# A change to a kernel

A Trainium2 kernel in raw Bass. Each change is traced through the code before it is run; then its result is given, and at the end why.

## The inputs

From the reference program:

~~~python
D_MODEL = 2048
BATCH = 1
SEQ = 256
DEPTH = 1
EPS = 1e-6
N_BRANCH = 3
BRANCH_WIDTH = D_MODEL // 4
SGU_GROUPS = 8
SGU_GROUP_DIM = BRANCH_WIDTH // SGU_GROUPS
SGU_CHUNK = 128
MOBA_HEADS = 8
MOBA_HEAD_DIM = BRANCH_WIDTH // MOBA_HEADS
MOBA_BLOCK = 256
MOBA_TOPK = 3
MOBA_QBLOCK = 64
POOL_WINDOWS = (2, 4, 8, 16)
POOL_GROUPS = 4
POOL_GROUP_DIM = BRANCH_WIDTH // POOL_GROUPS
IN_SPLIT_POINTS = tuple(BRANCH_WIDTH * i for i in range(1, 7))
IN_WIDTH = 6 * BRANCH_WIDTH + N_BRANCH * D_MODEL
D_FF = 11 * D_MODEL // 4
CONV_WIDTH = 3
N_MOD = 6
_first_inputs = first_inputs
_narrow_inputs = first_inputs
N_META = 16
MLA_HEADS = 16
Q_LORA = 512
KV_LORA = 512
QK_NOPE = 128
QK_ROPE = 64
V_HEAD = 128
ROPE_THETA = 10000.0
Q_BLOCK = 128
SSM_WIDTH = 1024
SSM_GROUP = 16
SSM_GROUPS = SSM_WIDTH // SSM_GROUP
SSM_STATE = 64
DT_MIN = 1e-3
DT_MAX = 1e-1
N_BRANCH_2 = 2
D_FF_2 = -(-8 * D_MODEL // (3 * 256)) * 256
OFF_Q = Q_LORA
OFF_KV = OFF_Q + KV_LORA
def setup_inputs(seed=0):
    out = dict(first_inputs(seed))
    for name, value in second_inputs(seed + 1).items():
        if name != "x":
            out[name + "_2"] = value
    return out
def setup_inputs(seed=0):
    import zlib
    import numpy as np
    out = dict(_drawn_inputs(seed))
    spreads = {}
    factors = {'meta_tokens_2': 8.0,
     'norm_mix_2': 8.0,
     'w_in_2': 4.114,
     'norm_q_2': 8.0,
     'w_q_up_2': 8.0,
     'norm_kv_2': 8.0,
     'w_kv_up_2': 7.282,
     'w_attn_proj_2': 7.275,
     'ssm_lambda_re_2': 64.0,
     'ssm_lambda_im_2': 64.0,
     'ssm_log_step_2': 64.0,
     'ssm_b_re_2': 64.0,
     'ssm_b_im_2': 64.0,
     'ssm_c_re_2': 64.0,
     'ssm_c_im_2': 64.0,
     'ssm_d_2': 5.05,
     'w_glu_val_2': 4.436,
     'w_glu_gate_2': 8.0,
     'w_out_2': 3.797,
     'norm_ffn_2': 64.0,
     'norm_final_2': 7.662}
    for name, (base, spread) in spreads.items():
        noise = np.random.default_rng([zlib.crc32(name.encode()), seed]).standard_normal(out[name].shape)
        drawn = base * np.exp(spread * noise) if base else spread * noise
        out[name] = __import__('jax').numpy.asarray(drawn.astype(out[name].dtype))
    for name, factor in factors.items():
        out[name] = (out[name] * factor).astype(out[name].dtype)
    return out
~~~

## The kernel

This version passes the check below. Parts that the changes do not touch are left out, as marked.

~~~python
from contextlib import ExitStack, contextmanager
import numpy as np
import concourse.bass as bass
from concourse import mybir
F32 = mybir.dt.float32
F32R = mybir.dt.float32r
ALU = mybir.AluOpType
ACT = mybir.ActivationFunctionType
AX = mybir.AxisListType
P = 128
D = 2048
KD = D // P
S = 256
# ... lines 14 to 16 left out
C = 512
GK = 4
# ... lines 19 to 29 left out
SSM = 1024
KS = SSM // P
# ... lines 32 to 54 left out
G_IN1, G_MERGE, G_OUT1, G_UP, G_DOWN = 72, 12, 16, 88, 48
G_IN2, G_HEADS, G_PROJ, G_GLU, G_OUT2 = 48, 16, 16, 16, 16
N_GROUPS = G_IN1 + G_MERGE + G_OUT1 + G_UP + G_DOWN + G_IN2 + G_HEADS + G_PROJ + G_GLU + G_OUT2 + G_UP + G_DOWN
G_BEFORE_HEADS = G_IN1 + G_MERGE + G_OUT1 + G_UP + G_DOWN + G_IN2
N_FRONT = 2 * D // C * (KD // GK)
A_IN, A_OUT, A_UP = 36, 12, 16
class Tally:
# ... lines 62 to 69 left out
    def slot(self):
# ... lines 71 to 75 left out
    def early(self, n):
        return self.i is None and self.base + self.k < n
    def add(self, n=1):
        self.k += n
# ... lines 80 to 91 left out
        self.eng, self.sem, self.t = eng, sem, Tally()
# ... lines 93 to 96 left out
def block_program(nc, a, out):
    with ExitStack() as ctx:
        base = (nc.sbuf_base + 63) // 64 * 64
        K = 1024
        def at(name, shape, kb, dt=F32):
            size = int(np.prod(shape[1:])) * 4
            assert base + kb * K + size <= nc.sbuf_usable_end, (name, kb)
            return nc.alloc_sbuf_tensor_at(name, shape, dt, offset=base + int(kb * K))
        sems = {}
        def sem(name):
            if name not in sems:
# ... lines 108 to 115 stand in the diff
            t = at(name, shape, pos[0], dt)
            pos[0] += (int(np.prod(shape[1:])) * 4 + 31) // 32 * 32 / K
            return t
        ident = small("ident", [P, P])
        brow = small("bias_rows", [P, 2, C])
# ... lines 121 to 124 left out
        cond = small("cond", [P, KD])
# ... lines 126 to 133 left out
        ssmd = small("ssm_d", [P, KS])
        tril = small("tril", [P, P])
        U = 87.8125
        assert pos[0] <= U, pos
        def u(name, shape, kb, dt=F32):
            return at(name, shape, U + kb, dt)
# ... lines 140 to 146 left out
        X0 = 64 - U
# ... lines 148 to 213 left out
        ml = [u(f"local{j}", [P, 4, P], 92.25 + 2 * j) for j in range(2)]
# ... lines 215 to 217 left out
        ysn = u("ys_nat", [P, KS, CH4, OCH], 66)
        gbuf = [u(f"gate_back{j}", [P, TT, C], 74 + 4 * j) for j in range(2)]
        ysT = [u("ysT_hi", [P, KS, S], 32, F32R), u("ysT_lo", [P, KS, S], 40, F32R)]
        attf = u("att_cols", [P, KD, S], 32)
        qnT = [u("qnT0", [P, 2, S], 48), u("qnT1", [P, 2, S], 66)]
        qrt = u("q_rope_tmp", [P, S], 50)
        qrT = [u("qrT0", [P, S], 51), u("qrT1", [P, S], 68)]
        knT = [u("knT0", [P, 2, L], 52), u("knT1", [P, 2, L], 69)]
        vn2 = [u("v2_0", [P, 3, 2 * NOPE], 54.25), u("v2_1", [P, 3, 2 * NOPE], 71.25)]
# ... lines 227 to 233 stand in the diff
        m2 = u("m2", [P, TT, D], 98)
        rowM = u("rowM", [P, D], 48)
        junk2 = u("junk2", [P, D], 40)
# ... lines 237 to 239 left out
        acc = [ctx.enter_context(nc.psum_tensor(f"acc{i}", [P, 2, C], F32)) for i in range(2)]
        tp = [ctx.enter_context(nc.psum_tensor(f"tp{i}", [P, C], F32)) for i in range(2)]
        ms = [ctx.enter_context(nc.psum_tensor(f"ms{i}", [P, C], F32)) for i in range(2)]
        block = ctx.enter_context(nc.Block())
        raw_in = [sem(f"raw_in{i}") for i in range(4)]
        ada_used, hi_made, lo_made, pe_used = sem("ada_used"), sem("hi_made"), sem("lo_made"), sem("pe_used")
        ada_in = [sem("ada_in0"), sem("ada_in1")]
        mod_used, mod_acc, mod_sum = sem("mod_used"), sem("mod_acc"), sem("mod_sum")
        acc_free = sem("acc_free")
# ... lines 249 to 258 left out
        def bank(n):
            return acc[n % 2]
        @block.sync
        def _(sp):
            def load(slot, src):
                sp.dma_start(raw[:, slot].rearrange("p k c -> p (k c)"), src).then_inc(raw_in[slot], 16)
# ... lines 265 to 274 left out
                load(j, a["w_stream"][j])
            def load_ada(dst, slot, src):
                sp.dma_start(dst[slot][:].rearrange("p k c -> p (k c)"), src).then_inc(ada_in[slot], 16)
# ... lines 278 to 284 stand in the diff
                    sp.wait_ge(mod_used, r + 1)
                    load_ada(ada1, r % 2, a["ada_stream"][N_FRONT + r + 2])
                n = s // 4 - BRANCH - 1
                if s % 4 == 3 and n >= 0:
# ... lines 289 to 295 stand in the diff
                    sp.wait_ge(sem("g1_act"), n + 1)
                    sp.dma_start(a["g1_dram"][n], gs1[n % 2][:]).then_inc(g1_saved[n % 2], 16)
            for j in range(2):
# ... lines 299 to 305 stand in the diff
                    load_ada(ada2, s % 2, a["ada_stream"][N_FRONT + A_IN + s + 2])
# ... lines 307 to 316 stand in the diff
            a_up = N_FRONT + A_IN + A_OUT
            stream(g_up, g_up + 4)
            for j in range(2):
                load_ada(ada3, j, a["ada_stream"][a_up + j])
# ... lines 321 to 327 stand in the diff
            stream(g_up + 4 + 4 * (A_UP - 2), g_lat + 8)
            for s in range(8):
                one(g_lat + 8 + s)
# ... lines 331 to 340 left out
            for n in range(8):
                for s in range(4):
                    one(g_lat + 16 + 4 * n + s)
                sp.wait_ge(sem("g_act"), n + 1)
                sp.dma_start(a["g_dram"][n], gst[n % 2][:]).then_inc(sem("g_saved"), 16)
            def local(j):
                sp.wait_ge(sem("k_nat"), j + 1)
                sp.dma_start(a["k_dram"][j], knat[:]).then_inc(sem("k_out"), 16)
                sp.wait_ge(sem("k_out"), 16 * (j + 1))
                if j >= 2:
                    sp.wait_ge(sem("y_full"), j - 1)
                for k in range(CH4):
                    s0 = CH4 - 1 - k
                    w = (CH4 - s0) * 32
                    sp.dma_start(ml[j % 2][k * 32:(k + 1) * 32, :, s0 * 32:P],
                                 a["k_dram"][j].rearrange("(q c) w -> c q w", q=4)[:, :, 0:w]).then_inc(sem("ml_in"), 16)
            gh = G_BEFORE_HEADS
            one(gh)
            one(gh + 1)
            local(0)
            for j in range(KS):
                one(gh + 2 + 2 * j)
                one(gh + 3 + 2 * j)
                if j + 1 < KS:
                    local(j + 1)
            sp.wait_ge(sem("gelu"), 1)
            sp.wait_ge(sem("head_free"), 2 * KS)
            for t in range(CH4):
# ... lines 369 to 377 stand in the diff
                sp.wait_ge(sem("fin"), t + 1)
                sp.dma_start(out[0, t * P:(t + 1) * P], fin[:, t]).then_inc(sem("out"), 16)
            sp.wait_ge(sem("out"), 16 * TT)
        @block.gpsimd
        def _(pool):
# ... lines 383 to 385 left out
            def fetch(name, dst, src):
                pool.dma_start(dst, src).then_inc(sem("ld_" + name), 16)
# ... lines 388 to 426 left out
            for n in range(2, 4 * 3 + BRANCH):
                pool.wait_ge(acc_free, n - 1)
# ... lines 429 to 463 left out
            pool.wait_ge(pe_used, G_IN1 + G_MERGE + 4)
# ... lines 465 to 475 left out
            pool.wait_ge(pe_used, G_IN1 + G_MERGE + G_OUT1 + G_UP)
# ... lines 477 to 480 left out
            pool.wait_ge(pe_used, G_IN1 + G_MERGE + G_OUT1 + G_UP + G_DOWN)
# ... lines 482 to 487 left out
            pool.dma_start(a["x_dram"], x[:]).then_inc(sem("x_saved"), 16)
# ... lines 489 to 587 left out
            def table(j):
# ... lines 589 to 605 left out
                if j >= 2:
                    pool.wait_ge(sem("y_full"), j - 1)
# ... lines 608 to 612 left out
                halves(c5[b], 1, 5, ALU.subtract)
# ... lines 614 to 622 left out
            for j in range(KS):
                table(j)
            pool.wait_ge(sem("xs"), KS)
# ... lines 626 to 635 stand in the diff
            rsqrt_mean(D, [(P, 0, 2)])
            pool.wait_ge(pe_used, N_GROUPS - G_DOWN)
            fetch("rowF", rowF[:], bc(a["norm_final"]))
            rsqrt_chunks(8)
        @block.scalar
        def _(act):
            chain = Chain(act, sem("act_chain"))
            m, rounds, his = Tally(), Tally(), Tally()
            sc = nc.scalar
            def split():
# ... lines 646 to 654 stand in the diff
                sc.activation(dst, tp[rounds.slot % 2][:, 0:w], ACT.Copy).then_inc(tp_hi, 1)
                rounds.add()
            def turns_hi(dst, n):
                for k in range(n // 2):
                    turn_hi(dst[:, 2 * k:2 * k + 2, :].rearrange("p a b -> p (a b)"))
            def squares(src, junk, where, cs, more=False):
                for k, c in enumerate(cs):
                    ins = sc.activation(junk(k), src(k), ACT.Square, accum_out=ssq[:where, c:c + 1])
                    if k < len(cs) - 1 or more:
# ... lines 664 to 666 left out
            sc.activation(cond[:], cond[:], ACT.Silu).then_inc(sem("cond"), 1)
# ... lines 668 to 671 left out
            turns_hi(h1T[0], KD)
# ... lines 673 to 677 left out
            def gate(n):
                act.wait_ge(acc_free, BRANCH + n + 1)
                v = gs1[n % 2][:].rearrange("p t c -> p (t c)")
                sc.activation(v, v, ACT.Sigmoid).then_inc(sem("g1_act"), 1)
            def gelu(n):
                act.wait_ge(acc_free, n + 1)
                v = pg[:, n].rearrange("p t c -> p (t c)")
                sc.activation(v, v, ACT.Gelu_apprx_tanh).then_inc(sem("p_act"), 1)
            def copy_round(r, dst, w):
                act.wait_ge(tp_full, r + 1)
                sc.activation(dst, tp[r % 2][:, 0:w], ACT.Copy).then_inc(tp_free[r % 2], 1)
            def hi_round(r, dst):
                act.wait_ge(tp_full, r + 1)
                sc.activation(dst, tp[r % 2][:], ACT.Copy).then_inc(tp_hi, 1)
            def pool_out(r):
# ... lines 693 to 697 left out
                sc.activation(y3T[0][:, 2, 2 * r:2 * r + 2], yp[:, 2 * r:2 * r + 2], ACT.Copy).then_inc(sem("yp_hi"), 1)
# ... lines 699 to 723 left out
            def qk_copy(hp):
# ... lines 725 to 728 left out
                sc.activation(q[:, S:2 * S], tp[r % 2][:, S:2 * S], ACT.Copy).then_inc(tp_free[r % 2], 1)
            for hp in range(4):
# ... lines 731 to 741 left out
                sc.activation(y3T[0][:, 1, hp], ms[1][:, 0:S], ACT.Copy).then_inc(sem("y3_hi"), 1)
# ... lines 743 to 755 left out
            def chunk_squares(y, n, ready):
                act.wait_ge(acc_free, ready)
# ... lines 758 to 776 left out
            def up1(c, last=False):
                act.wait_ge(pe_used, upc.n * 4 + (G_IN1 + G_MERGE + G_OUT1 + 4))
# ... lines 779 to 788 left out
                sc.activation(zc[:, 0:2], zc[:, 0:2], ACT.Gelu_apprx_tanh).then_inc(sem("z_gelu"), 1)
# ... lines 790 to 792 left out
                sc.activation(hid[0][:, bass.ds(c * 2, 2), :], zc[:, 0:2], ACT.Copy).then_inc(sem("hid_hi"), 1)
# ... lines 794 to 819 left out
            sc.activation(krwh[:], krw[:], ACT.Copy).then_inc(sem("krw_hi"), 1)
# ... lines 821 to 839 left out
            sc.activation(scol[:, 7], scol[:, 7], ACT.Sin).then_inc(sem("trig"), 1)
            sc.activation(scol[:, 8], scol[:, 8], ACT.Sin).then_inc(sem("trig"), 1)
            def gates(n):
                for _ in range(4):
                    split()
                act.wait_ge(pe_used, G_BEFORE_HEADS - 32 + 4 * (n + 1))
# ... lines 846 to 849 left out
                act.sem_inc(acc_free, 1)
            for n in range(8):
                gates(n)
            def turn_copy(parts):
# ... lines 854 to 857 left out
                ins.then_inc(tp_free[rounds.slot % 2], 1)
                rounds.add()
            def q_copy(j):
                act.wait_ge(sem("qn_full"), j + 1)
                sc.activation(qnT[j % 2][:].rearrange("p h s -> p (h s)"), acc[0][:, 0], ACT.Copy).then_inc(sem("qn"), 1)
            def k_copy(j):
                act.wait_ge(sem("kn_full"), j + 1)
                sc.activation(knT[j % 2][:], acc[1][:, :, 0:L], ACT.Copy).then_inc(sem("kn"), 1)
            def v_copy(j):
                act.wait_ge(sem("v_full"), j + 1)
                sc.activation(vn2[j % 2][:, 0:2], acc[0][:, 0].rearrange("p (t d) -> p t d", t=2), ACT.Copy).then_inc(sem("vn"), 1)
# ... lines 869 to 871 left out
            def p_copy(n):
                w = (n % 2 + 1) * P
                turn_copy([(pT2[:, n % 2, 0:w], P, 0, w), (pT2[:META, n % 2, 2 * P:3 * P], META, 2 * P, 3 * P)])
            def unit_exp(n):
                exps(sc2, META + (n % 2 + 1) * P)
# ... lines 877 to 884 left out
            def head_copy(e):
                act.wait_ge(sem("head_out"), e + 1)
                sc.activation(attf[:, e], acc[0][:, 1, 0:S], ACT.Copy).then_inc(sem("head_free"), 1)
            def att_hi(p):
                act.wait_ge(sem("head_free"), 4 * (p + 1))
                sc.activation(attT[0][:, 4 * p:4 * p + 4], attf[:, 4 * p:4 * p + 4], ACT.Copy).then_inc(sem("att_hi"), 1)
            for j in range(KS):
                more = j + 1 < KS
                unit_exp(0)
                if j:
# ... lines 895 to 929 stand in the diff
            sc.activation(ysT[0][:].rearrange("p j (c t) -> p j c t", t=CH4), ysn[:].rearrange("p j t c -> p j c t"),
                          ACT.Copy).then_inc(sem("ys_hi"), 1)
            for _ in range(8):
                split()
            glu = Tally()
            with engine_loop(act, 2, (m, 8), (glu, 2)) as i:
                for j in range(2):
                    for _ in range(2):
                        split()
                    act.wait_ge(pe_used, m.n - 2)
                    sc.activation(gtmp[:, j], bank(0)[:], ACT.Sigmoid).then_inc(sem("glu_sig"), 1)
                    for _ in range(2):
                        split()
                    glu.add()
            turns_hi(mxT[0], KD)
            with engine_loop(act, 2, (m, 8)) as i:
                for _ in range(8):
# ... lines 947 to 951 left out
            def up2(c):
                for _ in range(4):
                    split()
                act.wait_ge(pe_used, m.n - 2)
                act.wait_ge(sem("hid_lo"), up2c.n + FC)
                sc.activation(zc[:, 0:2], bank(up2c.slot)[:, 0].rearrange("p (f s) -> p f s", s=S),
                              ACT.Silu).then_inc(sem("z_silu"), 1)
                act.wait_ge(sem("z_mul"), up2c.n + FC + 1)
                sc.activation(hid[0][:, bass.ds(c * 2, 2), :], zc[:, 0:2], ACT.Copy).then_inc(sem("hid_hi"), 1)
# ... lines 961 to 971 left out
        def _(dve):
            chain = Chain(dve, sem("dve_chain"))
            m, chunks, rounds, los, norms = Tally(), Tally(), Tally(), Tally(), Tally()
            v = nc.vector
# ... lines 976 to 982 stand in the diff
                    split()
                dve.wait_ge(pe_used, m.n - 2)
                b = bank(chunks.slot)
                chunks.add()
                return b
            def turn_lo(lo, hi, w=2 * S):
                dve.wait_ge(tp_hi, los.n + 1)
                v.tensor_tensor(lo, tp[rounds.slot % 2][:, 0:w], hi.bitcast(F32), ALU.subtract).then_inc(tp_free[rounds.slot % 2], 1)
# ... lines 991 to 996 left out
            def turn_copy(parts):
                dve.wait_ge(tp_full, rounds.n + 1)
                t = tp[rounds.slot % 2]
                for dst, np_, c0, c1 in parts:
                    ins = v.tensor_copy(dst, t[:np_, c0:c1])
                ins.then_inc(tp_free[rounds.slot % 2], 1)
# ... lines 1003 to 1044 left out
            def evac(c):
                n = c - BRANCH
                dve.wait_ge(pe_used, 4 * c + 4)
# ... lines 1048 to 1051 left out
                v.tensor_tensor(o, bank(c)[:], brow[:, c % 2:c % 2 + 1, :].to_broadcast([P, TT, C]), ALU.add).then_inc(acc_free, 1)
# ... lines 1053 to 1065 left out
            def lo_round(r, lo, hi):
                dve.wait_ge(tp_hi, los.n + 1)
                v.tensor_tensor(lo, tp[r % 2][:], hi.bitcast(F32), ALU.subtract).then_inc(tp_free[r % 2], 1)
# ... lines 1069 to 1075 left out
            def pool_lo(r):
                dve.wait_ge(sem("yp_hi"), r + 1)
                k = slice(2 * r, 2 * r + 2)
                v.tensor_tensor(y3T[1][:, 2, k], yp[:, k], y3T[0][:, 2, k].bitcast(F32), ALU.subtract).then_inc(sem("yp_lo"), 1)
# ... lines 1080 to 1124 left out
            def pair_lo(hp):
                dve.wait_ge(sem("y3_hi"), hp + 1)
                v.tensor_tensor(y3T[1][:, 1, hp], ms[1][:, 0:S], y3T[0][:, 1, hp].bitcast(F32), ALU.subtract).then_inc(sem("y3_lo"), 1)
# ... lines 1128 to 1163 left out
            for i in range(G_MERGE):
# ... lines 1165 to 1168 left out
                dve.wait_ge(pe_used, G_IN1 + i + 1)
                dve.wait_ge(sem(f"ld_g1_{br}"), 16 * (n + 1))
                o, b = cols(merged, n), bank(BRANCH + 12 + i)
                if br == 0:
                    chain(v.tensor_tensor(o, b[:], gb1[br][:], ALU.mult))
                    dve.sem_inc(acc_free, 1)
                    dve.sem_inc(sem("g1_used"), 1)
                else:
                    chain(v.tensor_tensor(mtmp[:], b[:], gb1[br][:], ALU.mult))
                    dve.sem_inc(acc_free, 1)
# ... lines 1179 to 1186 left out
            for n in range(4):
                for g in range(4):
# ... lines 1189 to 1200 left out
                    if n == 3 and g == 2:
                        dve.wait_ge(tp_full, rounds.n + 1)
                        chain(v.tensor_copy(modr2[0:D // P], tp[rounds.slot % 2][0:D // P, 0:P]))
                        dve.sem_inc(tp_free[rounds.slot % 2], 1)
# ... lines 1205 to 1207 left out
                v.tensor_copy(cols(y1, n), b[:]).then_inc(acc_free, 1)
            dve.wait_ge(acc_free, chunks.n)
# ... lines 1210 to 1226 left out
            def up1(c, last=False):
# ... lines 1228 to 1237 left out
                dve.sem_inc(acc_free, 1)
# ... lines 1239 to 1248 left out
                v.tensor_tensor(lo, zc[:, 0:2], hi.bitcast(F32), ALU.subtract).then_inc(sem("hid_lo"), 1)
# ... lines 1250 to 1267 left out
            dve.sem_inc(tp_free[rounds.slot % 2], 1)
# ... lines 1269 to 1275 left out
            with engine_loop(dve, 2, (m, 24), (chunks, 2)) as i:
                for j in range(2):
                    b = finish(12)
                    v.tensor_copy(y2[:, :, bass.ds((i * 2 + j) * C, C)], b[:]).then_inc(acc_free, 1)
            dve.wait_ge(acc_free, chunks.n)
# ... lines 1281 to 1289 left out
            v.tensor_tensor(krwl[:], krw[:], krwh[:].bitcast(F32), ALU.subtract).then_inc(sem("krw_lo"), 1)
# ... lines 1291 to 1313 left out
            dve.sem_inc(tp_free[rounds.slot % 2], 1)
# ... lines 1315 to 1317 left out
            dve.sem_inc(acc_free, 1)
# ... lines 1319 to 1322 left out
            dve.sem_inc(acc_free, 1)
# ... lines 1324 to 1333 left out
            for n in range(2):
# ... lines 1335 to 1338 left out
                dve.sem_inc(acc_free, 1)
# ... lines 1340 to 1394 left out
            def rotate_in(j):
# ... lines 1396 to 1403 left out
                dve.sem_inc(sem("s_rot"), 1)
# ... lines 1405 to 1412 left out
            def rotate_out(j):
                if j:
                    dve.wait_ge(sem("y_full"), j)
                cs_ = slice(MCH - 1, NCH - 1)
                zr, zi = (zz[:, r, :, cs_] for r in range(2))
                wr, wi = (W4[j % 2][:, r, :, cs_] for r in range(2))
                t0, t1 = (vt[:, r, :, 0:OCH] for r in range(2))
                tt(xx[:, 0], zr, wr, ALU.mult)
                tt(t0, zi, wi, ALU.mult)
                tt(xx[:, 1], zi, wr, ALU.mult)
                chain(tt(t1, zr, wi, ALU.mult))
                tt(xx[:, 0], xx[:, 0], t0, ALU.subtract)
                chain(tt(xx[:, 1], xx[:, 1], t1, ALU.add))
                dve.sem_inc(sem("xs"), 1)
            def q_rotate(j):
                dve.wait_ge(pe_used, G_BEFORE_HEADS + 2 * j + 1)
                v.tensor_tensor(qrt[:], acc[0][:, 1, S:2 * S], ropeT[1][:], ALU.mult)
                chain(v.tensor_tensor(qrT[j % 2][:], acc[0][:, 1, 0:S], ropeT[0][:], ALU.mult))
                v.tensor_tensor(qrT[j % 2][:], qrT[j % 2][:], qrt[:], ALU.add).then_inc(sem("q_rope"), 1)
            def meta_v(j):
                dve.wait_ge(pe_used, G_BEFORE_HEADS + 2 * j + 2)
                v.tensor_copy(vn2[j % 2][:META, 2], acc[0][:META, 1, 2 * P:4 * P]).then_inc(sem("vm"), 1)
            def local_nat(j):
# ... lines 1436 to 1438 left out
                chain(v.scalar_tensor_tensor(knat[:], eyek[:], ssmd[:, j:j + 1], tp[rounds.slot % 2][:, 0:P], ALU.mult, ALU.add))
                dve.sem_inc(tp_free[rounds.slot % 2], 1)
                dve.sem_inc(sem("k_nat"), 1)
                rounds.add(1)
            def unit(n):
                w = META + (n % 2 + 1) * P
                dve.wait_ge(sem("sc_full"), units.n + 1)
                softmax_in(sc2, w, ms[n % 2][:, 0:w], SCALE2, mask2[:, n % 2, 0:w])
            def scale(j, n):
                w, f = META + (n % 2 + 1) * P, n % 4
# ... lines 1449 to 1454 stand in the diff
            meta_v(0)
            rounds.add(2)
            local_nat(0)
            split()
            for j in range(KS):
# ... lines 1460 to 1493 stand in the diff
                                    ysT[0][:].rearrange("p j (c t) -> p j c t", t=CH4).bitcast(F32),
                                    ALU.subtract).then_inc(sem("ys_lo"), 1)
                dve.wait_ge(sem(f"ld_gate{n % 2}"), 16 * (n // 2 + 1))
                chain(tt(cols(mix2, n), b[:], gbuf[n % 2][:], ALU.mult))
                dve.sem_inc(acc_free, 1)
                dve.sem_inc(sem("g_used"), 1)
            for n in range(4):
                finish(2)
                dve.wait_ge(sem("glu_sig"), n + 1)
                dve.sem_inc(acc_free, 1)
                finish(2)
                j = n % 2
                chain(tt(gtmp[:, j], bank(1)[:], gtmp[:, j], ALU.mult))
                dve.sem_inc(acc_free, 1)
# ... lines 1508 to 1515 left out
            def add_to_x(times, groups):
                with engine_loop(dve, times, (m, 2 * groups), (chunks, 2)) as i:
                    for j in range(2):
                        b = finish(groups)
                        o = x[:, :, bass.ds((i * 2 + j) * C, C)]
                        tt(o, b[:], o, ALU.add).then_inc(acc_free, 1)
            dve.wait_ge(sem("ld_xre"), 16)
            add_to_x(2, 4)
            dve.wait_ge(acc_free, chunks.n)
# ... lines 1525 to 1532 left out
            with engine_loop(dve, FC // 2, (m, 8), (chunks, 2), (up2, 2), (chain.t, 2)) as i:
                for j in range(2):
# ... lines 1535 to 1537 left out
                    dve.sem_inc(acc_free, 1)
# ... lines 1539 to 1541 left out
                    v.tensor_tensor(lo, zc[:, 0:2], hi.bitcast(F32), ALU.subtract).then_inc(sem("hid_lo"), 1)
# ... lines 1543 to 1545 left out
            tt(cols(x, 2), b[:], cols(x, 2), ALU.add).then_inc(acc_free, 1)
            for _ in range(10):
                split()
            dve.wait_ge(pe_used, N_GROUPS)
            tt(cols(x, 3), bank(1)[:], cols(x, 3), ALU.add).then_inc(acc_free, 1)
            chunks.add()
            dve.wait_ge(acc_free, chunks.n)
# ... lines 1553 to 1557 left out
        def _(pe):
            m, chunks, rounds = Tally(), Tally(), Tally()
            mm, tr = nc.tensor.matmul, nc.tensor.transpose
            def begin_chunk():
                if not chunks.early(2):
                    pe.wait_ge(acc_free, chunks.n - 1)
                b = bank(chunks.slot)
                chunks.add()
# ... lines 1566 to 1572 stand in the diff
            def three(o, sh, sl, mh, ml, start, stop, share=False):
                mm(o, sl, mh, start=start, stop=False, skip_group_check=share)
                mm(o, sh, ml, start=False, stop=False, skip_group_check=share)
                return mm(o, sh, mh, start=False, stop=stop, skip_group_check=share)
            def rows_chunk(xT, tiles, groups, off=0, k0=0, meta=None, hidden=None):
                b = begin_chunk()
                k = 0
                kt = sum(groups)
                for n in groups:
# ... lines 1582 to 1584 left out
                    for t in range(tiles):
                        for q in range(n):
                            c0 = off + t * P
                            ins = three(b[:, t], xT[0][:, k0 + k + q, c0:c0 + P], xT[1][:, k0 + k + q, c0:c0 + P],
                                        whi[:, s, q], wlo[:, s, q], k + q == 0, k + q == kt - 1)
# ... lines 1590 to 1605 left out
            def turn(blocks):
                if not rounds.early(2):
                    pe.wait_ge(tp_free[rounds.slot % 2], rounds.on_bank(rounds.slot % 2))
# ... lines 1609 to 1644 left out
            def rows_group(b, xT, g):
                s = begin_group()
                for t in range(TT):
                    for q in range(GK):
                        k = g * GK + q
                        ins = three(b[:, t], xT[0][:, k, t * P:(t + 1) * P], xT[1][:, k, t * P:(t + 1) * P],
                                    whi[:, s, q], wlo[:, s, q], k == 0, k == KD - 1)
                end_group(ins)
# ... lines 1653 to 1719 left out
            pe.wait_ge(acc_free, Z_ + 1)
# ... lines 1721 to 1729 left out
            def qk_turn(hp):
                pe.wait_ge(acc_free, K_ + 1)
# ... lines 1732 to 1748 left out
            def pv1(hp, n):
                h, qt = divmod(n, 2)
                copied(R1[f"p{4 * hp + n}"])
                if n == 0:
                    if hp:
                        pe.wait_ge(sem("y3_lo"), hp)
                    else:
                        pe.wait_ge(sem("yp_hi"), 2)
                        pe.wait_ge(acc_free, VA_ + 1)
# ... lines 1758 to 1876 left out
            pe.wait_ge(acc_free, chunks.n - 1)
# ... lines 1878 to 1882 left out
            for k in range(4):
                c = slice(k * P, (k + 1) * P)
                turn([(kvlat[:META, 2, c], 0), (kvlat[:, 0, c], META), (kvlat[:, 1, c], META + P)])
            with engine_loop(pe, 4, (m, 8), (chunks, 2)) as i:
                for _ in range(2):
                    rows_chunk(nT, TT, [4] * 4, META)
            turned()
            def q_nope(j):
# ... lines 1891 to 1893 left out
                for h in range(2):
                    for q in range(GK):
                        ins = three(acc[0][:, 0, h * S:(h + 1) * S], whi[:, s, q, h * P:(h + 1) * P], wlo[:, s, q, h * P:(h + 1) * P],
                                    qlT[0][:, q], qlT[1][:, q], q == 0, q == GK - 1)
                ins.then_inc(sem("qn_full"), 1)
            def q_rope(j):
                s = m.slot % 2
                if j:
                    pe.wait_ge(sem("head_free"), 2 * (j - 1))
                    pe.wait_ge(sem("y_cp"), j - 1)
                for r in range(2):
                    for q in range(GK):
                        c0 = (2 + r) * P
                        ins = three(acc[0][:, 1, r * S:(r + 1) * S], whi[:, s, q, c0:c0 + P], wlo[:, s, q, c0:c0 + P],
                                    qlT[0][:, q], qlT[1][:, q], q == 0, q == GK - 1)
                end_group(ins)
            def k_nope(j):
                s = begin_group()
                if j:
                    pe.wait_ge(sem("s_rot"), j)
                for h in range(2):
                    for q in range(GK):
                        ins = three(acc[1][:, h, 0:L], whi[:, s, q, h * P:(h + 1) * P], wlo[:, s, q, h * P:(h + 1) * P],
# ... lines 1917 to 1923 stand in the diff
                        c0 = META + t * P
                        ins = three(acc[0][:, 0, t * S:(t + 1) * S], kvT[0][:, q, c0:c0 + P], kvT[1][:, q, c0:c0 + P],
# ... lines 1926 to 1932 stand in the diff
                for q in range(GK):
                    ins = three(acc[0][0:META, 1, 2 * P:4 * P], kvT[0][:, q, 0:META], kvT[1][:, q, 0:META],
                                whi[:, s, q, 2 * P:4 * P], wlo[:, s, q, 2 * P:4 * P], q == 0, q == GK - 1)
                end_group(ins)
            def b_turns(j):
                pe.wait_ge(sem("tab_made"), j + 1)
                for r in range(2):
                    turn([(bsrc[:, r, q], q * P) for q in range(4)])
                return rounds.n - 1
            def local(j):
                pe.wait_ge(tp_free[rounds.slot % 2], rounds.on_bank(rounds.slot % 2))
                k = tp[rounds.slot % 2]
                for q in range(4):
                    for r in range(2):
                        ins = mm(k[q * 32:(q + 1) * 32, 0:P], bsrc[:, r, q, 0:32], c5[j % 2][:, r, q, 0:P], start=r == 0, stop=r == 1)
                ins.then_inc(tp_full, 1)
                rounds.add()
            def scores(j, n):
                h, qt = divmod(n, 2)
                w = META + (qt + 1) * P
                bk = ms[n % 2]
                u_ = 4 * j + n
                if n == 0:
                    pe.wait_ge(sem("qn"), j + 1)
                    pe.wait_ge(sem("kn"), j + 1)
                    pe.wait_ge(sem("q_rope"), j + 1)
                if u_ >= 2:
                    pe.wait_ge(sem("max"), MAX0 + u_ - 1)
                mm(bk[:, 0:w], qnT[j % 2][:, h, qt * P:(qt + 1) * P], knT[j % 2][:, h, 0:w], start=True, stop=False)
                mm(bk[:, 0:w], qrT[j % 2][h * ROPE:(h + 1) * ROPE, qt * P:(qt + 1) * P],
                   krT[h * ROPE:(h + 1) * ROPE, 0:w], start=False, stop=True).then_inc(sem("sc_full"), 1)
# ... lines 1964 to 1989 left out
            def outputs(j):
                pe.wait_ge(sem("ml_in"), 64 * (j + 1))
                pe.wait_ge(sem("xs"), j + 1)
                for q in range(4):
                    o = acc[0][:, 1, q * OCH:(q + 1) * OCH]
# ... lines 1995 to 1997 left out
                ins.then_inc(sem("y_full"), 1)
            MAX0 = 16
            pe.wait_ge(acc_free, chunks.n)
# ... lines 2001 to 2004 left out
            v_rows(0)
            v_meta(0)
# ... lines 2007 to 2012 stand in the diff
                states(j, rb)
# ... lines 2014 to 2054 stand in the diff
                    rows_chunk(ysT, TT, [4] * 2)
            pe.wait_ge(sem("mix2"), 1)
            turns(mix2, KD)
            turned()
            with engine_loop(pe, 2, (m, 8), (chunks, 2)) as i:
                for _ in range(2):
                    rows_chunk(mxT, TT, [4] * 4)
            pe.wait_ge(sem("m2"), 1)
            turns(m2, KD)
# ... lines 2064 to 2066 left out
def kernel(**inputs):
# ... lines 2068 to 2071 left out
    def groups(w, tiles=None, width=C):
# ... lines 2073 to 2140 left out
    one = np.float32
# ... lines 2142 to 2168 left out
    aps = {k: nc.dram_tensor(k, v.shape, F32, kind="ExternalInput").ap() for k, v in feed.items()}
    aps["x_dram"] = nc.dram_tensor("x_dram", (P, TT, D), F32, kind="Internal").ap()
    aps["u_dram"] = nc.dram_tensor("u_dram", (P, KS, CH4, NCH), F32, kind="Internal").ap()
    aps["g_dram"] = nc.dram_tensor("g_dram", (8, P, TT, C), F32, kind="Internal").ap()
    aps["k_dram"] = nc.dram_tensor("k_dram", (KS, P, P), F32, kind="Internal").ap()
    aps["y_dram"] = nc.dram_tensor("y_dram", (P, KS, CH4, OCH), F32, kind="Internal").ap()
    aps["g1_dram"] = nc.dram_tensor("g1_dram", (12, P, TT, C), F32, kind="Internal").ap()
    aps["mod_dram"] = nc.dram_tensor("mod_dram", (NMOD - 2, D), F32, kind="Internal").ap()
# ... lines 2177 to 2180 left out
~~~

## The check

Each version is built for the chip and then run in the instruction-level simulator with its race detector on. The run must end, and the outputs must be finite and agree with the reference within bounds. A version can fail by a data race, a semaphore race, a deadlock, NaN or inf, wrong values, a read of memory that it has not written, or a refusal by the build. The simulator fills memory that was never written with NaN and refuses most reads of bytes that still belong to an earlier tile.

## Change 1, to the kernel above

~~~diff
--- before.py
+++ after.py
@@ -108,8 +108,8 @@
                 sems[name] = ctx.enter_context(nc.semaphore(name))
             return sems[name]
         raw = at("w_raw", [P, 4, GK, C], 0)
-        whi = at("w_hi", [P, 2, GK, C], 32, F32R)
-        wlo = at("w_lo", [P, 2, GK, C], 48, F32R)
+        whi = at("w_hi", [P, 4, GK, C], 32, F32R)
+        wlo = at("w_lo", [P, 4, GK, C], 0, F32R)
         x = at("x_res", [P, TT, D], 64)
         pos = [80.0]
         def small(name, shape, dt=F32):
@@ -227,7 +227,7 @@
         sc2 = u("scores2", [P, 2, L], 57.25)
         pT2 = u("probsT2", [P, 2, 3 * P], 59.5)
         ropeT = [u("rope_cos", [P, S], X0 + 14.75), u("rope_sin", [P, S], 118.25)]
-        attT = [u("attT_hi", [P, KD, S], 98, F32R), u("attT_lo", [P, KD, S], 8, F32R)]
+        attT = [u("attT_hi", [P, KD, S], 98, F32R), u("attT_lo", [P, KD, S], X0, F32R)]
         mix2 = u("mix2", [P, TT, D], 48)
         gtmp = u("glu_tmp", [P, 2, TT, C], 24)
         mxT = [u("mxT_hi", [P, KD, S], 66, F32R), u("mxT_lo", [P, KD, S], 82, F32R)]
@@ -278,7 +278,7 @@
             for j in range(2):
                 load_ada(ada1, j, a["ada_stream"][N_FRONT + j])
             for s in range(G_IN1):
-                sp.wait_ge(lo_made, s + 1)
+                sp.wait_ge(pe_used, s + 1)
                 load(s % 4, a["w_stream"][s + 4])
                 r = s // 2 - 1
                 if s % 2 == 0 and s and r + 2 < A_IN:
@@ -289,7 +289,7 @@
                     sp.wait_ge(sem("g1_act"), n + 1)
                     sp.dma_start(a["g1_dram"][n], gs1[n % 2][:]).then_inc(g1_saved[n % 2], 16)
             for s in range(G_MERGE):
-                sp.wait_ge(lo_made, G_IN1 + s + 1)
+                sp.wait_ge(pe_used, G_IN1 + s + 1)
                 load(s % 4, a["w_stream"][G_IN1 + s + 4])
                 if s == 3:
                     n = 4 * 3 - 1
@@ -299,7 +299,7 @@
                 load_ada(ada2, j, a["ada_stream"][N_FRONT + A_IN + j])
             for s in range(G_OUT1):
                 g_ = G_IN1 + G_MERGE + s
-                sp.wait_ge(lo_made, g_ + 1)
+                sp.wait_ge(pe_used, g_ + 1)
                 load(s % 4, a["w_stream"][g_ + 4])
                 if s + 2 < A_OUT:
                     sp.wait_ge(mod_used, A_IN + s + 1)
@@ -307,10 +307,10 @@
             def stream(g0, g1):
                 with sp.Fori(0, (g1 - g0) // 4) as i:
                     for j in range(4):
-                        sp.wait_ge(lo_made, i * 4 + (g0 + j + 1))
+                        sp.wait_ge(pe_used, i * 4 + (g0 + j + 1))
                         load(j, row(a["w_stream"], i * 4 + (g0 + j + 4)))
             def one(g_):
-                sp.wait_ge(lo_made, g_ + 1)
+                sp.wait_ge(pe_used, g_ + 1)
                 load(g_ % 4, a["w_stream"][g_ + 4])
             g_lat = G_BEFORE_HEADS - G_IN2
             g_up = G_IN1 + G_MERGE + G_OUT1
@@ -321,7 +321,7 @@
             with sp.Fori(0, A_UP // 2 - 1) as i:
                 for j in range(2):
                     for q in range(4):
-                        sp.wait_ge(lo_made, i * 8 + (g_up + 4 + 4 * j + q + 1))
+                        sp.wait_ge(pe_used, i * 8 + (g_up + 4 + 4 * j + q + 1))
                         load(q, row(a["w_stream"], i * 8 + (g_up + 8 + 4 * j + q)))
                     sp.wait_ge(mod_used, i * 2 + (A_IN + A_OUT + j + 1))
                     load_ada(ada3, j, row(a["ada_stream"], i * 2 + (a_up + 2 + j)))
@@ -369,9 +369,9 @@
                 for q in range(4):
                     sp.dma_start(a["y_dram"][q * 32:(q + 1) * 32, :, t],
                                  ys[t * 32:(t + 1) * 32].rearrange("p (j q) c -> p j q c", q=4)[:, :, q]).then_inc(sem("y_out"), 16)
+            one(gh + 18)
             sp.wait_ge(sem("y_out"), 256)
             sp.dma_start(ysn[:], a["y_dram"]).then_inc(sem("y_in"), 16)
-            one(gh + 18)
             one(gh + 19)
             stream(gh + 20, N_GROUPS - 4)
             for t in range(TT):
@@ -626,10 +626,12 @@
             pool.wait_ge(sem("y_full"), KS)
             pool.wait_ge(sem("head_free"), 2 * KS)
             pool.wait_ge(sem("g_saved"), 16 * 8)
-            fetch("xre", x[:], a["x_dram"])
             for n in range(8):
                 if n >= 2:
                     pool.wait_ge(sem("g_used"), n - 1)
+                if n == 4:
+                    pool.wait_ge(pe_used, G_BEFORE_HEADS + G_HEADS + G_PROJ)
+                    fetch("xre", x[:], a["x_dram"])
                 fetch(f"gate{n % 2}", gbuf[n % 2][:], a["g_dram"][n])
             pool.wait_ge(sem("mixT"), 1)
             fetch("rowM", rowM[:], bc(a["norm_ffn"]))
@@ -646,9 +648,7 @@
                 s = m.slot
                 up = 0 if m.i is None else m.i * (m.per // 4)
                 act.wait_ge(raw_in[s % 4], (up + (N_FRONT + s) // 4 + 1) * 16)
-                if not m.early(2):
-                    act.wait_ge(pe_used, m.n - 1)
-                sc.activation(whi[:, s % 2], raw[:, s % 4], ACT.Copy).then_inc(hi_made, 1)
+                sc.activation(whi[:, s % 4], raw[:, s % 4], ACT.Copy).then_inc(hi_made, 1)
                 m.add()
             def turn_hi(dst, w=2 * S):
                 act.wait_ge(tp_full, rounds.n + 1)
@@ -895,35 +895,36 @@
                     head_copy(2 * j - 1)
                 if more:
                     q_copy(j + 1)
+                else:
+                    att_hi(1)
                 unit_exp(1)
                 p_copy(0)
-                if more:
-                    split()
+                split()
                 unit_exp(2)
                 if more:
                     k_copy(j + 1)
+                else:
+                    att_hi(2)
                 p_copy(1)
-                unit_exp(3)
                 if more:
                     v_copy(j + 1)
                 head_copy(2 * j)
-                p_copy(2)
                 if more:
                     b_copy()
                     rounds.add(1)
+                p_copy(2)
+                unit_exp(3)
                 act.wait_ge(sem("y_full"), j + 1)
                 sc.activation(ys[:, 4 * j:4 * j + 4].rearrange("p q c -> p (q c)"), acc[0][:, 1, 0:4 * OCH], ACT.Copy).then_inc(sem("y_cp"), 1)
                 p_copy(3)
-                if more:
-                    split()
-                else:
-                    for p in range(3):
-                        att_hi(p)
+                split()
+                if j == KS - 2:
+                    att_hi(0)
             head_copy(2 * KS - 1)
             att_hi(3)
             act.wait_ge(sem("y_cp"), KS)
             sc.activation(ys[:], ys[:], ACT.Gelu_apprx_tanh).then_inc(sem("gelu"), 1)
-            for _ in range(8):
+            for _ in range(6):
                 split()
             act.wait_ge(sem("y_in"), 16)
             act.wait_ge(sem("att_lo"), 4)
@@ -976,7 +977,7 @@
             def split():
                 s = m.slot
                 dve.wait_ge(hi_made, m.n + 1)
-                v.tensor_tensor(wlo[:, s % 2], raw[:, s % 4], whi[:, s % 2].bitcast(F32), ALU.subtract).then_inc(lo_made, 1)
+                v.tensor_tensor(wlo[:, s % 4], raw[:, s % 4], whi[:, s % 4].bitcast(F32), ALU.subtract).then_inc(lo_made, 1)
                 m.add()
             def finish(n=4):
                 for _ in range(n):
@@ -1449,6 +1450,10 @@
                 dve.wait_ge(sem("exp"), 16 + 4 * j + n + 1)
                 chain(v.reciprocal(rinv[:, f:f + 1], rsum[:, f:f + 1]))
                 v.tensor_scalar(sc2[:, n % 2, 0:w], sc2[:, n % 2, 0:w], rinv[:, f:f + 1], None, ALU.mult).then_inc(sem("p2_scaled"), 1)
+            def att_lo(p):
+                dve.wait_ge(sem("att_hi"), p + 1)
+                k = slice(4 * p, 4 * p + 4)
+                v.tensor_tensor(attT[1][:, k], attf[:, k], attT[0][:, k].bitcast(F32), ALU.subtract).then_inc(sem("att_lo"), 1)
             dve.wait_ge(sem("ld_ropeT"), 32)
             q_rotate(0)
             split()
@@ -1460,34 +1465,35 @@
                 more = j + 1 < KS
                 unit(0)
                 rotate_in(j)
+                if not more:
+                    att_lo(0)
                 scale(j, 0)
                 unit(1)
                 if more:
                     q_rotate(j + 1)
+                else:
+                    att_lo(1)
+                scale(j, 1)
                 scans(j)
-                scale(j, 1)
                 unit(2)
+                split()
+                scale(j, 2)
+                rotate_out(j)
+                unit(3)
+                rounds.add(2)
                 if more:
-                    split()
-                rotate_out(j)
-                scale(j, 2)
-                unit(3)
-                rounds.add(3)
-                if more:
-                    meta_v(j + 1)
                     rounds.add(2)
                     local_nat(j + 1)
+                    meta_v(j + 1)
+                else:
+                    att_lo(2)
+                rounds.add(2)
                 scale(j, 3)
-                rounds.add(1)
-                if more:
-                    split()
-            dve.wait_ge(sem("y_full"), KS)
-            for p in range(4):
-                dve.wait_ge(sem("att_hi"), p + 1)
-                k = slice(4 * p, 4 * p + 4)
-                v.tensor_tensor(attT[1][:, k], attf[:, k], attT[0][:, k].bitcast(F32), ALU.subtract).then_inc(sem("att_lo"), 1)
+                split()
+            att_lo(3)
             for n in range(4):
-                b = finish()
+                finish(4 if n else 2)
+                b = bank(n + 1)
                 if n == 1:
                     dve.wait_ge(sem("ys_hi"), 1)
                     v.tensor_tensor(ysT[1][:].rearrange("p j (c t) -> p j c t", t=CH4), ysn[:].rearrange("p j t c -> p j c t"),
@@ -1566,7 +1572,7 @@
                 return b
             def begin_group():
                 pe.wait_ge(lo_made, m.n + 1)
-                return m.slot % 2
+                return m.slot % 4
             def end_group(ins):
                 ins.then_inc(pe_used, 1)
                 m.add()
@@ -1917,7 +1923,7 @@
                                     kvT[0][:, q], kvT[1][:, q], q == 0, q == GK - 1)
                 ins.then_inc(sem("kn_full"), 1)
             def v_rows(j):
-                s = m.slot % 2
+                s = m.slot % 4
                 pe.wait_ge(sem("qn"), j + 1)
                 for t in range(TT):
                     for q in range(GK):
@@ -1926,7 +1932,7 @@
                                     whi[:, s, q, 2 * P:4 * P], wlo[:, s, q, 2 * P:4 * P], q == 0, q == GK - 1)
                 ins.then_inc(sem("v_full"), 1)
             def v_meta(j):
-                s = m.slot % 2
+                s = m.slot % 4
                 pe.wait_ge(sem("q_rope"), j + 1)
                 if j:
                     pe.wait_ge(sem("head_free"), 2 * j - 1)
@@ -2007,6 +2013,9 @@
             rb = b_turns(0)
             local(0)
             pe.wait_ge(sem("vm"), 1)
+            def proj(g):
+                pe.wait_ge(sem("att_lo"), g + 1)
+                rows_group(acc[1], attT, g)
             for j in range(KS):
                 more = j + 1 < KS
                 scores(j, 0)
@@ -2014,41 +2023,50 @@
                 if j:
                     pe.wait_ge(sem("y_cp"), j)
                     pv(j - 1, 1, r2, r3)
+                scores(j, 1)
                 if more:
                     q_nope(j + 1)
-                scores(j, 1)
-                if more:
                     q_rope(j + 1)
+                else:
+                    pe.wait_ge(sem("s_rot"), KS)
+                    proj(0)
                 r0 = p_turn(j, 0)
                 scores(j, 2)
                 if more:
                     k_nope(j + 1)
+                else:
+                    proj(1)
                 r1 = p_turn(j, 1)
                 scores(j, 3)
                 if more:
                     v_rows(j + 1)
                     pe.wait_ge(sem("q_rope"), j + 2)
                 else:
+                    proj(2)
                     pe.wait_ge(sem("head_free"), 2 * j)
                 pv(j, 0, r0, r1)
+                if more:
+                    rb = b_turns(j + 1)
+                    local(j + 1)
                 r2 = p_turn(j, 2)
                 if more:
                     v_meta(j + 1)
-                    rb = b_turns(j + 1)
-                    local(j + 1)
                     pe.wait_ge(sem("vm"), j + 2)
                 pe.wait_ge(sem("head_free"), 2 * j + 1)
                 outputs(j)
                 r3 = p_turn(j, 3)
             pe.wait_ge(sem("y_cp"), KS)
             pv(KS - 1, 1, r2, r3)
+            proj(3)
+            chunks.add()
             pe.wait_ge(sem("head_free"), 2 * KS)
-            for n in range(4):
-                b = begin_chunk()
+            for n in range(1, 4):
+                if n > 1:
+                    pe.wait_ge(acc_free, chunks.n - 1)
+                chunks.add()
                 for g in range(4):
-                    if n == 0:
-                        pe.wait_ge(sem("att_lo"), g + 1)
-                    rows_group(b, attT, g)
+                    rows_group(bank(n + 1), attT, g)
+            pe.wait_ge(acc_free, chunks.n)
             pe.wait_ge(sem("ys_lo"), 1)
             with engine_loop(pe, 2, (m, 8), (chunks, 4)) as i:
                 for _ in range(4):
~~~

### Trace

1. The hunks in order.
- Buffers: `whi` grows to 4 slots (32..64 KiB); `wlo` becomes 4 slots at 0, on top of `raw`.
- `attT_lo` moves to `X0`, absolute 64..80 KiB, the bytes of `x`.
- SP: five sites (`one`, `stream` and the front loops) wait on `pe_used` instead of `lo_made`; `one(gh + 18)` moves ahead of the `y_out` wait.
- Pool: `fetch("xre")` moves to n == 4 behind a `pe_used` wait.
- ACT `split`: loses its `pe_used` wait, slot `s % 4`. ACT head loop: copies reordered, `att_hi` spread out, splits unconditional, 8 later splits become 6.
- DVE: `split` uses `s % 4`; `att_lo` helper added; head loop reordered; `finish(4 if n else 2)`, `bank(n + 1)`.
- PE: `begin_group`, `v_rows` and `v_meta` use `m.slot % 4`; `proj` added; turns reordered; projection loop starts at n = 1 on `acc[1]`.

2. Space. One slot is 4·512·4 = 8 KiB. `whi` is 32 KiB at 32, ending at 64 where `x` starts. `wlo` is 32 KiB at 0, ending at 32. No growth past the old extent.

3. Does the in-place low half hold? `v.tensor_tensor(wlo[:, s % 4], raw[:, s % 4], whi[:, s % 4].bitcast(F32), ALU.subtract)` reads and writes the same 4-byte elements with the same pattern, after `dve.wait_ge(hi_made, m.n + 1)`, which comes after ACT's read of `raw`. Aligned overlap of element with itself is sound; two-input fp32 has no 2-port split.

4. Is ACT's dropped wait covered? Group s writes `whi[s % 4]`, last used by group s-4. ACT waits `raw_in[s % 4]` for the load of s, and SP issued that load after `pe_used >= s - 3`, meaning group s-4 is finished. Example: group 288 is loaded after `pe_used` 285, which is group 284's end. This closes, provided each PE reader of a slot belongs to the group stored there.

5. That proviso needs every PE slot index. `begin_group` returns `m.slot % 4`. `v_rows` and `v_meta` are changed to `% 4`. `q_rope` is printed with `s = m.slot % 2`, and no hunk reaches it: the hunk at 1917 opens inside `k_nope`, after it, and the one at 1566 precedes it; the line offset is +6 on both sides, so nothing between them changed. Which slot does `q_rope` read?
G_BEFORE_HEADS = 72+12+16+88+48+48 = 284, and 284 % 4 = 0. The q group of head pair j is 284 + 2j.
- j = 0: group 284, `% 4` = 0, `% 2` = 0. Right slot.
- j = 1: group 286, splits wrote slot 2; `% 2` = 0. Wrong slot.
- j = 7: group 298, slot 2; `% 2` = 0. Wrong again.
Odd j reads slot 0 instead of slot 2.

6. Who writes slot 0 while `q_rope(1)` reads it? SP runs `one(gh)`: `sp.wait_ge(pe_used, g_ + 1)` with g_ = 284, so at `pe_used` 285 it issues `load(0, a["w_stream"][288])`. `pe_used` 285 is posted by the end of `q_rope(0)`. The DMA writes `raw[:, 0]`, whose bytes are `wlo[:, 0]`.
PE reaches `q_rope(1)` within loop trip j = 0, after `q_nope(1)`. Its group is 286, whose ready count is `lo_made` 287; neither that nor any other printed wait of `q_rope(1)` (`head_free` 0, `y_cp` 0) concerns the completion of load 288. The ordering on that load would be `raw_in[0]`, then `hi_made` 289, then `lo_made` 289, waited for only by group 288's `begin_group`. In the other direction SP's issue depends on 285 alone, not on 287, the end of `q_rope(1)`.
The DMA write to `wlo[:, 0]` and the matmul reads of `wlo[:, s, q, ...]` with s = 0 are therefore unordered on every schedule.

7. Could ACT or DVE order them indirectly? ACT's split of group 288 stands after `p_copy(0)` of j = 0, which needs a turn PE issues after `q_rope(1)`; DVE's split of 288 stands after `q_rotate(1)`, which waits for `pe_used` 287. Both therefore write after the faulty read, taking the two DVE splits before the loop as 286 and 287. They do not order the DMA, which has already been issued. `whi[:, 0]` at that time still holds group 284.

8. Values as well: `q_rope(1)` would multiply the rope columns of group 284's high half with raw fp32 weights of group 288, or 284's low half, instead of group 286. So even without a race report, the odd pairs' rope queries would be wrong.

9. Remaining places, briefly. Turn order: PE does p0, p1, b, b, local, p2, p3. ACT copies p0, p1, b's, skips one, p2, p3. DVE adds 2, adds 2, `local_nat` adds 1, adds 2. All make 7, with matching parity.

10. Split counts: ACT 16 + 6 = 22 against 14 + 8 = 22; DVE 16 + 2 + 12 = 30 against 14 + 16 = 30. Consistent.

11. Deadlock? At j = 7 the split of 302 needs load 302, released by `pe_used` 299, the end of q group 298, which is earlier. Split 303 needs 300, the end of group 299. `proj(0)` needs `att_lo` 1, which DVE issues ahead of `scale(7, 0)`, with `att_hi(0)` at ACT's j = 6. `one(gh + 16)` and `one(gh + 17)` wait for `proj(0)` and `proj(1)`, both ahead of `outputs(7)`. No cycle.

12. `attT_lo` at 64..80 covers `rope_cos` at 78.75..79.75. Slices 14 and 15 are written by `att_lo(3)`, after the last `q_rotate(7)` on the same DVE, whose product is chained. Apart from `x` and `m2`, other tenants of that region, and of `attT_hi`'s at U + 98, are in left-out lines. `xre` overwrites it only after `pe_used` 284+16+16 = 316, when the projection groups 300..315 are finished. This closes.

13. Weighing. The certain fault is `q_rope`'s leftover `m.slot % 2`, first met at j = 1. Its first expression is an unordered DMA write to `raw[:, 0]` under PE's reads of the aliased `wlo[:, 0]`; the wrong values come only at the final comparison. With the race detector on, the forecast is a data race, with wrong values second.

Verdict before the run: it fails with a data race (chance of passing: 3 in 100).

### Result

The version failed with a data race.

~~~text
RaceCondition: Single-core race (core 0)
READ(w_lo_51) without proper synchronization with prior op WRITE(w_raw_49) that updates raw_in0 to 1296, but this READ only waited on raw_in0 >= 1280. The prior op is SDMA packets on HWDGE queue of SP (qSPDynamicHW) engines 0,1,2,3,4,5,6,7,8,9,10,11,12,13,14,15 (#422 on engine 0).
Prior Instruction I-873 :  SP DMACopy wait:S[pe_used]>=285 out=[dt.float32@w_raw_49_set:[[8192, 128], [1, 2048]]] in=[dt.float32@w_stream_set+75497472:[[2048, 128], [1, 2048]]] queue=qSPDynamicHW mode=Copy oob_is_err=True cce_op=AluOpType.bypass single_packet=False ant_dge_precooked=True  update:S[raw_in0]+=16
Current Instruction I-15097 :  PE Matmult wait:S[y_cp]>=0 out=[dt.float32@acc0_set+512:[[1024, 128], [1, 256]]] in=[dt.float32r@qlT_hi_140_set:[[1024, 128], [1, 256]], dt.float32r@w_lo_51_set+256:[[8192, 128], [1, 128]]] start_tensor_calc=True stop_tensor_calc=False tile_size=(128, 128) tile_position=(0, 0) 
~~~

## Trying a fix

Step 5 found it: `q_rope` keeps `s = m.slot % 2`. For group 286 that reads slot 0 of `wlo`, the bytes of `raw[:, 0]`, which I-873 refills once `pe_used` reaches 285. That load brings `raw_in0` to 1296, while I-15097 is covered only to 1280.

~~~diff
--- before.py
+++ after.py
@@ -1904,5 +1904,5 @@
                 ins.then_inc(sem("qn_full"), 1)
             def q_rope(j):
-                s = m.slot % 2
+                s = m.slot % 4
                 if j:
                     pe.wait_ge(sem("head_free"), 2 * (j - 1))
~~~

With `% 4`, `q_rope(j)` reads the slot that `q_nope(j)` waited for, and that slot is reloaded only after the group's own end. No other printed PE slot index keeps `% 2`. The patch changes no count and no space. What remains is a second fault behind the first: left-out tenants of 64 to 80 KiB under the moved `attT_lo`, or the reordered head turns. Steps 9 to 11 speak for a pass. Chance of passing: 77 in 100.

The patched version passed the check.

The pass confirms the one-index repair in the simulator; the patched version was not run on a chip. It cures the fault: `q_rope` now reads its own group's slot. It adds no wait and gives up no part of the change. The forecast's slot "that `q_nope(j)` waited for" rests on that function's left-out opening lines. No other place to mend shows in the printed code, and no run tested a hunk alone.

## Why change 1 failed

The deciding rule is the code's: a reader must use the slot its group was stored in, because `pe_used` releases a slot by group number. Before the change the printed slots of `whi` and `wlo` were all `% 2`, ACT's `split` waited for `pe_used`, and `wlo` stood at 48, apart from `raw`. A chip would be harmed too: the wrong slot gives wrong weights whatever the timing.

The trace in hindsight. The forecast was right. Steps 5 and 6 decided it, naming the exact pair of load and read.

Step 1 is false where it says "five sites": the lines changed from `lo_made` to `pe_used` are six, namely the G_IN1, G_MERGE and G_OUT1 loops, `stream`, `one` and the A_UP loop. Step 1 is also false where it says the projection loop starts at n = 1 on `acc[1]`: `rows_group(bank(n + 1), attT, g)` uses `acc[0]` at n = 1, and it is `proj` that uses `acc[1]`.

Step 6's "ready count is `lo_made` 287" rests on `q_nope`'s left-out opening lines, and step 12 leaves other tenants of the moved buffers to left-out lines. The patched version's pass settles, in the simulator, the doubts of steps 9 to 12 about turn parity, split counts, deadlock and the placement of `attT`. Step 8's wrong values were not observed: the failing run stopped at the race.

To carry over. When the number of slots of a rotating buffer changes, look for every reader and writer that computes its own slot index, including functions the diff does not touch. Evaluate old and new index for the first group where they differ.
